# A change to a kernel

A Trainium2 kernel in raw Bass. Each change is traced through the code before it is run; then its result is given, and at the end why.

## The inputs

From the reference program:

~~~python
D_MODEL = 1024
BATCH = 1
SEQ = 512
DEPTH = 2
N_A_LAYERS = DEPTH // 2
N_B_LAYERS = DEPTH - N_A_LAYERS
D_FF = 2816
RMS_EPS = 1e-6
RWKV_HEAD_DIM = 64
RWKV_HEADS = D_MODEL // RWKV_HEAD_DIM
D_DECAY_LORA = 64
D_AAA_LORA = 64
D_MV_LORA = 32
D_GATE_LORA = 64
GN_EPS = 64e-5
DIL_GROUPS = ((128, 1), (512, 4), (2048, 16))
N_GROUPS = len(DIL_GROUPS)
ATTN_HEAD_DIM = 64
ATTN_HEADS = D_MODEL // ATTN_HEAD_DIM
Q_WIDTH = N_GROUPS * ATTN_HEADS * ATTN_HEAD_DIM
NEG_INF = -1e30
kernel_name = "rwkv7_yoco_dilated_macaron"
_drawn_inputs = setup_inputs
def setup_inputs(seed: int = 0) -> dict:
    key = jax.random.key(seed)
    ks = iter(jax.random.split(key, 40))
    f32 = jnp.float32
    D, F, NA, NB = D_MODEL, D_FF, N_A_LAYERS, N_B_LAYERS
    H, N = RWKV_HEADS, RWKV_HEAD_DIM
    def nrm(shape, scale):
        return jax.random.normal(next(ks), shape, f32) * scale
    def gain(shape):
        return 1.0 + nrm(shape, 0.02)
    def unif(shape, lo, hi):
        return jax.random.uniform(next(ks), shape, f32, lo, hi)
    return {
        "x": nrm((BATCH, SEQ, D), 1.0),
        "ffn_norm": gain((DEPTH, 2, D)),
        "ffn_w_in": nrm((DEPTH, 2, D, 2 * F), D ** -0.5),
        "ffn_w_out": nrm((DEPTH, 2, F, D), F ** -0.5),
        "mix_norm": gain((DEPTH, D)),
        "rwkv_mu": unif((NA, 6, D), 0.0, 1.0),
        "rwkv_w_rkv": nrm((NA, 3, D, D), D ** -0.5),
        "rwkv_w0": unif((NA, D), -5.0, -1.0),
        "rwkv_w1": nrm((NA, D, D_DECAY_LORA), D ** -0.5),
        "rwkv_w2": nrm((NA, D_DECAY_LORA, D), 0.1 * D_DECAY_LORA ** -0.5),
        "rwkv_a0": nrm((NA, D), 0.1),
        "rwkv_a1": nrm((NA, D, D_AAA_LORA), D ** -0.5),
        "rwkv_a2": nrm((NA, D_AAA_LORA, D), 0.5 * D_AAA_LORA ** -0.5),
        "rwkv_v0": 1.0 + nrm((NA - 1, D), 0.1),
        "rwkv_v1": nrm((NA - 1, D, D_MV_LORA), D ** -0.5),
        "rwkv_v2": nrm((NA - 1, D_MV_LORA, D), 0.5 * D_MV_LORA ** -0.5),
        "rwkv_g1": nrm((NA, D, D_GATE_LORA), D ** -0.5),
        "rwkv_g2": nrm((NA, D_GATE_LORA, D), D_GATE_LORA ** -0.5),
        "rwkv_k_k": 0.85 + nrm((NA, D), 0.05),
        "rwkv_k_a": 1.0 + nrm((NA, D), 0.05),
        "rwkv_r_k": nrm((NA, H, N), 0.1),
        "rwkv_ln_w": gain((NA, D)),
        "rwkv_ln_b": nrm((NA, D), 0.02),
        "rwkv_w_o": nrm((NA, D, D), D ** -0.5),
        "kv_norm": gain((D,)),
        "w_kv": nrm((D, 2 * Q_WIDTH), D ** -0.5),
        "k_norm": gain((N_GROUPS, ATTN_HEAD_DIM)),
        "attn_w_q": nrm((NB, D, Q_WIDTH), D ** -0.5),
        "q_norm": gain((NB, N_GROUPS, ATTN_HEAD_DIM)),
        "attn_w_o": nrm((NB, ATTN_HEADS * ATTN_HEAD_DIM, D), (ATTN_HEADS * ATTN_HEAD_DIM) ** -0.5),
    }
def setup_inputs(seed=0):
    import zlib
    import numpy as np
    out = dict(_drawn_inputs(seed))
    spreads = {}
    factors = {'ffn_norm': 3.323,
     'mix_norm': 2.884,
     'rwkv_w1': 8.0,
     'rwkv_w2': 8.0,
     'rwkv_k_k': 3.06,
     'rwkv_ln_w': 5.329,
     'rwkv_ln_b': 5.223,
     'kv_norm': 8.0,
     'k_norm': 8.0,
     'q_norm': 8.0}
    for name, (base, spread) in spreads.items():
        noise = np.random.default_rng([zlib.crc32(name.encode()), seed]).standard_normal(out[name].shape)
        drawn = base * np.exp(spread * noise) if base else spread * noise
        out[name] = __import__('jax').numpy.asarray(drawn.astype(out[name].dtype))
    for name, factor in factors.items():
        out[name] = (out[name] * factor).astype(out[name].dtype)
    return out
~~~

## The kernel

This version passes the check below. Parts that the changes do not touch are left out, as marked.

~~~python
from contextlib import ExitStack
import numpy as np
import concourse.bass as bass
from concourse import mybir
F32 = mybir.dt.float32
F32R = mybir.dt.float32r
ALU = mybir.AluOpType
ACT = mybir.ActivationFunctionType
AX = mybir.AxisListType
BF16 = mybir.dt.bfloat16
NEG = -1e30
P = 128
SLOTS = 4
LEAD = SLOTS - 1
CHUNK = 1024
# ... lines 16 to 33 left out
def rwkv_steps(pairs, chunks):
    order = []
    for entry in ORDER.split():
        place, n = entry.split(".")
        at = max(place.find("+"), place.find("-"))
# ... lines 39 to 49 left out
    last = max(steps.index(("s", pairs - 1, chunks - 1)), steps.index(("gp", pairs - 2, 0)),
               steps.index(("ytp", pairs - 2, 0)))
# ... lines 52 to 56 left out
def build(nc, a, out, lo=0, upto=99):
    x_in = a["x"]
    _, T, D = x_in.shape
    KT = D // P
    FF = a["ffn_w_out"].shape[2]
    FT = FF // P
    TB = T // P
    EPS = 1e-6
    GROUPS = FT // 2
    G_CHUNKS = KT // 2
    FFN_CHUNKS = GROUPS * G_CHUNKS + FT
    assert T == 512 and D == 1024 and FT % 2 == 0 and GROUPS % 2 == 1 and (FT - 2) % SLOTS == 0
    ctx = ExitStack()
    with ctx:
        def sb(name, shape, dt=F32):
            return ctx.enter_context(nc.sbuf_tensor(name, shape, dt))
        def sem(name):
            return ctx.enter_context(nc.semaphore(name))
        GN_EPS = 64e-5
        psum = ctx.enter_context(nc.psum_tensor("bank", [P, 8, 512], F32))
        bank = [psum[:, i, :] for i in range(8)]
        def tensors(stack, **shapes):
            return [stack.enter_context(nc.sbuf_tensor(n, [P, *sh], dt)) for n, (sh, dt) in shapes.items()]
        CH, HD = 64, 64
        NC, UNITS = T // CH, 2 * TB
        K_SQ_AT = 3 * KT * P + 32 + KT * (T + 1) + 12 * T
        C2_GAP = K_SQ_AT - 2 * NC * 2 * CH - (5 * T + 4 * NC * (CH + 1) + 5 * CH + 40 + 4 * NC + 2 * NC * CH + T
                                              + NC * CH + 2 * NC * 2 * CH + KT * CH)
        x, w_hi, ident, ones, par, stat, umask, lmask, ident2, head_ind = tensors(
            ctx, x=((KT, T), F32), w_hi=((SLOTS, CHUNK), F32R), ident=((P,), F32), ones=((P,), F32),
            par=((256,), F32), stat=((4, 16), F32), umask=((2, P), F32), lmask=((LEVELS, CH), F32), ident2=((CH,), F32),
            head_ind=((KT, 2 * KT), F32))
        (w_raw,) = tensors(ctx, w_raw=((SLOTS, CHUNK), F32))
        with ExitStack() as c:
# ... lines 91 to 103 stand in the diff
            with ExitStack() as c1:
                lora_wa, lora_g, _, h, mixed, mix_hi, mix_lo, k_sq = tensors(
                    c1, lora_wa=((2, KT, P), F32), lora_g=((KT, P), F32), c1_gap=((32,), F32), h=((KT, T + 1), F32), mixed=((4, T), F32),
                    mix_hi=((4, T), F32R), mix_lo=((4, T), F32R), k_sq=((KT, T), F32))
            with ExitStack() as c2:
                (tw, ta, dec, undec, resets, pcum, yt, ysq, ys, state, decayed, zs, cst, bs, units_k, ktok, inv_u, ln_w, bv,
                 _, ar, sel, ucum, kk, tk, pend) = tensors(
                    c2, tw=((T,), F32), ta=((T,), F32), dec=((NC, CH + 1), F32), undec=((NC, CH + 1), F32),
# ... lines 112 to 122 left out
        NG = a["k_norm"].shape[0]
        HEADS = D // HD
        with ExitStack() as c:
# ... lines 126 to 133 left out
            with ExitStack() as c4:
                stage, raw, raw_sq, group_stat = tensors(
# ... lines 136 to 145 left out
        k_dram = nc.dram_tensor("k_dram", (NG, KT, P, T), F32, kind="Internal").ap()
        v_dram = nc.dram_tensor("v_dram", (NG, TB, P, D), F32, kind="Internal").ap()
        PAR = {}
# ... lines 149 to 163 left out
        for i, (name, _) in enumerate(vectors):
            PAR[name] = i * KT
        ROWS_A = P // KT
        def col(name, k):
            return par[:, PAR[name] + k:PAR[name] + k + 1]
# ... lines 169 to 196 left out
        S = {name: sem(f"rwkv_{name}") for name in EVENTS}
# ... lines 198 to 207 left out
        w_landed = [[sem(f"w_landed{i}_{h}") for h in range(2)] for i in range(SLOTS)]
        w_hi_ready = sem("w_hi_ready")
        w_lo_ready = sem("w_lo_ready")
        w_used = sem("w_used")
# ... lines 212 to 223 left out
        rstd_step = sem("rstd_step")
        squares_spread = sem("squares_spread")
        gate_scaled = sem("gate_scaled")
# ... lines 227 to 232 stand in the diff
        y_turned = sem("y_turned")
        y_ready = sem("y_ready")
# ... lines 235 to 250 stand in the diff
        def plus(const, i, step):
            return const if i is None else i * step + const
        def load_chunk(sp, c, halves, i=None, step=0):
            s = c % SLOTS
            if i is not None or c >= SLOTS:
                sp.wait_ge(w_lo_ready, plus(c - SLOTS + 1, i, step))
            for h, (src, place) in enumerate(halves):
                sp.dma_start(place(w_raw[:, s, :]), src).then_inc(w_landed[s][h], 16)
        def row_halves(src):
            return [(src[:, h * 512:(h + 1) * 512], lambda slot, h=h: slot[:, h * 512:(h + 1) * 512])
                    for h in range(2)]
        def column_halves(srcs):
            return [(src, lambda slot, h=h: slot.rearrange("p (kt n) -> p kt n", kt=2)[:, :, h * 256:(h + 1) * 256])
                    for h, src in enumerate(srcs)]
        def split_hi(act, c, i=None, step=0):
            s = c % SLOTS
            for h in range(2):
                act.wait_ge(w_landed[s][h], plus((c // SLOTS + 1) * 16, i, step * 16 // SLOTS))
            if i is not None or c >= SLOTS:
                act.wait_ge(w_used, plus(c - SLOTS + 1, i, step))
            act.activation(w_hi[:, s, :], w_raw[:, s, :], ACT.Copy).then_inc(w_hi_ready, 1)
        def split_lo(pool, c, i=None, step=0):
            s = c % SLOTS
            pool.wait_ge(w_hi_ready, plus(c + 1, i, step))
            pool.tensor_tensor(w_lo[:, s, :], w_raw[:, s, :], w_hi[:, s, :].bitcast(F32),
                               ALU.subtract).then_inc(w_lo_ready, 1)
        def split_hi_run(act, c, n):
            if n >= 2 * SLOTS:
                with act.Fori(0, n // SLOTS) as i:
                    for u in range(SLOTS):
                        split_hi(act, c + u, i, SLOTS)
                c, n = c + n // SLOTS * SLOTS, n % SLOTS
            for u in range(n):
                split_hi(act, c + u)
        def split_lo_run(pool, c, n):
            if n >= 2 * SLOTS:
                with pool.Fori(0, n // SLOTS) as i:
                    for u in range(SLOTS):
                        split_lo(pool, c + u, i, SLOTS)
                c, n = c + n // SLOTS * SLOTS, n % SLOTS
            for u in range(n):
                split_lo(pool, c + u)
        def products(pe, o, s, w0, x_hi, x_lo, start, stop):
            hi, lo = w_hi[:, s, w0:w0 + P], w_lo[:, s, w0:w0 + P]
            pe.matmul(o, hi, x_hi, start=start, stop=False)
            pe.matmul(o, hi, x_lo, start=False, stop=False)
            return pe.matmul(o, lo, x_hi, start=False, stop=stop)
        def products_turned(pe, o, s, w0, x_hi, x_lo, start, stop):
            hi, lo = w_hi[:, s, w0:w0 + 512], w_lo[:, s, w0:w0 + 512]
# ... lines 300 to 325 left out
                dve.scalar_tensor_tensor(xg_lo[:, m], x[:, m], col(ph["gain"], m), xg_hi[:, m].bitcast(F32),
                                         ALU.mult, ALU.subtract).then_inc(xg_lo_ready, 1)
# ... lines 328 to 355 left out
        def update_act(act, ph, first=0, end=KT):
# ... lines 357 to 372 left out
        def mean_square_pe(pe, ph, b):
# ... lines 374 to 376 left out
            ts = slice(b * P, (b + 1) * P) if b < TB else slice(b - TB, T, TB)
# ... lines 378 to 380 left out
        def spread_squares_pe(pe, ph):
# ... lines 382 to 385 left out
            pe.matmul(bank[7][:, :], ones[:, :], ssq[:, :], start=True, stop=True).then_inc(squares_spread, 1)
        def rstd_dve(dve, ph):
# ... lines 388 to 391 left out
            dve.tensor_scalar(rstd[:, :], bank[7][:, :], 1.0 / D, EPS, ALU.mult, ALU.add).then_inc(rstd_step, 1)
            dve.wait_ge(rstd_step, 2 * n + 1)
            dve.reciprocal(rstd[:, :], rstd[:, :]).then_inc(rstd_step, 1)
        def rstd_act(act, ph):
            act.wait_ge(rstd_step, 2 * (ph["rstd"] + 1))
            act.activation(rstd[:, :], rstd[:, :], ACT.Sqrt).then_inc(rstd_ready, 1)
# ... lines 398 to 402 left out
        def columns_dve(dve, ph):
# ... lines 404 to 406 left out
            dve.tensor_scalar(stat[:, 0, 0:n], bank[7][:, 0:n], 1.0 / D, EPS,
                              ALU.mult, ALU.add).then_inc(var_ready, 1)
            dve.wait_ge(var_ready, st + 1)
            dve.reciprocal(stat[:, 1, 0:n], stat[:, 0, 0:n]).then_inc(inv_ready, 1)
            if ph is not mix0:
                return
            dve.wait_ge(root_ready, st + 1)
            for b in range(TB):
                dve.tensor_scalar(diag[:, b], ident[:, :], stat[:, 2, b:b + 1], None,
                                  ALU.mult).then_inc(diag_ready, 1)
        def columns_act(act, ph):
# ... lines 418 to 525 stand in the diff
                            pe.wait_ge(xg_lo_ready, KT * ph["prep"] + place(ph, k) + 1)
                        for m in range(4):
                            if first and k == 0:
                                pe.wait_ge(x_new, KT * ph["x"] + place(ph, m) + 1)
                            if half == 1 and k == 0 and m == 3:
                                pe.wait_ge(rstd_step, 2 * ph["rstd"] + 1)
                            last = products(pe, bank[4 * half + m][:, :], s, kk * 512 + m * P,
                                            xg_hi[:, k], xg_lo[:, k], k == 0, k == KT - 1)
# ... lines 534 to 570 stand in the diff
            load_chunks(range(1))
            for first, n, v in PAR_LOADS:
                sp.dma_start(par_rows[first % P:first % P + n * KT, first // P, :],
                             v.rearrange("(k p) -> k p", p=P)).then_inc(par_landed, 16)
            for i, v in enumerate((a["k_norm"], a["q_norm"][0])):
                row = PAR_QK - P + i * NG
                for half in range(2):
                    sp.dma_start(par_rows[row:row + NG, 1, half * HD:(half + 1) * HD], v).then_inc(par_landed, 16)
            load_chunks(range(1, G_CHUNKS))
# ... lines 580 to 598 left out
        def start_act(act):
# ... lines 600 to 602 left out
            act.activation(par[:, 0:P], bank[0][:, 0:P], ACT.Copy).then_inc(par_ready, 1)
            act.activation(par[:, P:P + rows_b], bank[1][:, 0:rows_b], ACT.Copy).then_inc(par_ready, 1)
            act.wait_ge(par_ready, 2)
        HD = 64
        PAIRS_H = D // P
        CH = 64
        NC = T // CH
# ... lines 610 to 613 left out
        RING = 4
# ... lines 615 to 954 left out
        LEVEL_BANK = 3
# ... lines 956 to 1199 left out
            done(dve.tensor_tensor(x_even, x_even, level_columns(l, psum[:, LEVEL_BANK:LEVEL_BANK + 2, 0:P]), ALU.add), "xs")
# ... lines 1201 to 1397 left out
            read_work(dve.tensor_tensor(ys[:, :], ys[:, :], work_bank(q, "gate")[:, :], ALU.mult), q, "gate")
# ... lines 1399 to 1523 left out
        COLS = 512
        HALVES = D // COLS
# ... lines 1526 to 1533 left out
        KV_GROUPS = [(kind, g, hf) for gs in ((0,), tuple(range(1, NG))) for kind in "kv" for g in gs for hf in range(HALVES)]
# ... lines 1535 to 1582 left out
                dve.scalar_tensor_tensor(regrouped(xg_lo[:, k]), strided(x[:, k]), col(ph["gain"], k),
                                         regrouped(xg_hi[:, k].bitcast(F32)), ALU.mult, ALU.subtract).then_inc(xg_lo_ready, 1)
# ... lines 1585 to 1754 left out
        UNITS_A = [(q, f, half) for q in range(PAIRS_H) for f in range(2) for half in range(2)]
# ... lines 1756 to 1772 left out
        def attn_consts_dve(dve):
# ... lines 1774 to 1782 left out
            chain(dve.tensor_tensor(masks_f[:, 2].rearrange("p (j r) -> p j r", r=TB),
                                    masks_f[:, 0].rearrange("p (j r) -> p j r", r=TB),
                                    penalty[:, :].unsqueeze(1).to_broadcast([P, P // TB, TB]), ALU.add))
            chain(dve.tensor_copy(ident_bf[:, :], ident[:, :]))
            causal, band, dilated = range(3)
            for i, parts in enumerate([(None, causal, band, causal), (band, causal, band, causal),
                                       (causal, dilated) * 2, (causal, dilated) * 2]):
                for j, part in enumerate(parts):
                    dst = masks_bf[:, i, j * P:(j + 1) * P]
                    chain(dve.memset(dst, NEG) if part is None else dve.tensor_copy(dst, masks_f[:, part]))
# ... lines 1793 to 1799 stand in the diff
                load_wo(sp, ph, j)
            sp.wait_ge(w_used, ph["c0"] + len(Q_GROUPS) * QKV_CHUNKS)
            for q in range(PAIRS_H):
                if q >= 2:
                    sp.wait_ge(pv_done, 4 * (q - 1))
# ... lines 1805 to 1811 stand in the diff
            k, first = j % SLOTS * 2, 0 if j >= SLOTS else COLS
            load_chunk(sp, ph["c0"] + len(Q_GROUPS) * QKV_CHUNKS + j, [
                (a["attn_w_o"][0, (k + kk) * P:(k + kk + 1) * P, first:first + COLS],
                 lambda slot, kk=kk: slot[:, kk * COLS:(kk + 1) * COLS]) for kk in range(2)])
        def score_bank(i, hh):
            return bank[2 * (i % 2) + hh]
# ... lines 1818 to 1825 stand in the diff
                pe.matmul(score_bank(i, hh)[:, :], ident_bf[:, :], masks_bf[:, 2 * f + half], start=True, stop=False)
            for b in (2 * half, 2 * half + 1):
                blk = slice(b * P, (b + 1) * P)
# ... lines 1829 to 1832 left out
                for g, (k0, k1) in parts:
                    at = (b % 2) * 256 + (P if g == 2 or f == 0 and b == 0 else 0)
                    for hh in range(2):
                        rows = slice(hh * HD, (hh + 1) * HD)
# ... lines 1837 to 1839 left out
                        if b % 2 == 1 and g != 1:
                            last.then_inc(scores_done, 1)
        def turn_pe(pe, i):
            for hh in range(2):
                if i >= 1:
                    pe.wait_ge(turn_read[hh], i)
                pe.wait_ge(p_ready, 4 * i + 2 * hh + 2)
# ... lines 1847 to 1850 left out
        def pv_pe(pe, i):
            q, f, half = UNITS_A[i]
            if half == 0:
                if q >= 1:
# ... lines 1855 to 1862 stand in the diff
                b = 2 * half + e
                for kb in range(2):
                    if f == 0 and b == 0 and kb == 0:
                        continue
                    for hh in range(2):
                        cols = slice(hh * HD, (hh + 1) * HD)
# ... lines 1869 to 1871 left out
            last.then_inc(pv_done, 1)
        def spread_weights_pe(pe, q):
            pe.wait_ge(spread_source, 2 * (q + 1))
            if q == 1:
                pe.wait_ge(picked_done, 2 * TB)
            if q >= 2:
                pe.wait_ge(weighted, 3 * (q - 2) + 2)
# ... lines 1879 to 1882 left out
            last.then_inc(w_spread, 1)
        BATCHES = ((0, HEADS - 2, 0, 7), (HEADS - 2, HEADS, 2 * HEADS - 4, 3))
        def convert_pe(pe, n):
# ... lines 1886 to 1889 left out
            last.then_inc(converted, 1)
        def pick_dve(dve, n):
            h0, h1, at, to = BATCHES[n]
            cols = 2 * (h1 - h0)
            dve.wait_ge(converted, n + 1)
# ... lines 1895 to 1898 left out
        def differences_dve(dve, n):
            h0, h1, at, _ = BATCHES[n]
# ... lines 1901 to 1913 left out
        def weights_dve(dve, n):
            h0, h1, at, _ = BATCHES[n]
# ... lines 1916 to 2119 left out
        c, u, p, st, ssqs, cols, rstds, outs, ffns, before = 0, 0, 0, 0, 0, 0, 0, 0, 0, None
        for ph in plan:
# ... lines 2122 to 2152 left out
        CHUNKS = c
# ... lines 2154 to 2200 left out
_INS = ["x", "ffn_norm", "ffn_w_in", "ffn_w_out", "mix_norm", "rwkv_mu", "rwkv_w_rkv", "rwkv_w0", "rwkv_w1",
        "rwkv_w2", "rwkv_a0", "rwkv_a1", "rwkv_a2", "rwkv_g1", "rwkv_g2", "rwkv_k_k", "rwkv_k_a", "rwkv_r_k",
        "rwkv_ln_w", "rwkv_ln_b", "rwkv_w_o", "kv_norm", "w_kv", "k_norm", "attn_w_q", "q_norm", "attn_w_o"]
# ... lines 2204 to 2210 stand in the diff
        args[name] = nc.dram_tensor(f"in_{name}", arrays[f"in_{name}"].shape, F32, kind="ExternalInput").ap()
    out = nc.dram_tensor("out_x", inputs["x"].shape, F32, kind="ExternalOutput").ap()
    build(nc, args, out)
    return run_bass_kernel_spmd(nc, [arrays], core_ids=[0]).results[0]["out_x"]
~~~

## The check

Each version is built for the chip and then run in the instruction-level simulator with its race detector on. The run must end, and the outputs must be finite and agree with the reference within bounds. A version can fail by a data race, a semaphore race, a deadlock, NaN or inf, wrong values, a read of memory that it has not written, or a refusal by the build. The simulator fills memory that was never written with NaN and refuses most reads of bytes that still belong to an earlier tile.

## Change 1, to the kernel above

~~~diff
--- before.py
+++ after.py
@@ -91,13 +91,27 @@
             units_b, inv_g, _, bk, inv_x = tensors(
                 c, units_b=((2, NC, 3 * CH), F32), inv_g=((T // 2,), F32), units_gap=((3 * T // 2,), F32),
                 bk=((2, NC, 2, CH), F32), inv_x=((T,), F32))
-        w_lo, square, ssq, rstd, diag = tensors(
-            ctx, w_lo=((SLOTS, CHUNK), F32R), square=((2, T), F32), ssq=((T,), F32), rstd=((T,), F32),
-            diag=((TB, P), F32))
+        (w_lo,) = tensors(ctx, w_lo=((SLOTS, CHUNK), F32R))
         with ExitStack() as c:
-            xg_hi, xg_lo, hid_hi, hid_lo, gate, up = tensors(
-                c, xg_hi=((KT, T), F32R), xg_lo=((KT, T), F32R), hid_hi=((FT, T), F32R), hid_lo=((FT, T), F32R),
-                gate=((2, T), F32), up=((2, T), F32))
+            (hid_first,) = tensors(c, hid_first=((2, 2, T), F32R))
+        square, ssq, diag, rstd = tensors(
+            ctx, square=((2, T), F32), ssq=((T,), F32), diag=((TB, P), F32), rstd=((T,), F32))
+        HT, KP = T // 2, KT // 2
+        with ExitStack() as c:
+            with ExitStack() as c1:
+                xg_hi, xg_lo = tensors(c1, xg_hi=((KT, T), F32R), xg_lo=((KT, T), F32R))
+            (hid,) = tensors(c, hid=((FT, T), F32))
+            with ExitStack() as c1:
+                xa, xs = tensors(c1, xa=((KP, 2, T), F32), xs=((3, KP, HT), F32))
+            with ExitStack() as c1:
+                (hid_hl,) = tensors(c1, hid_hl=((2, SLOTS, T), F32R))
+            xa_lo, xs_lo, xa_hi, xs_hi = tensors(
+                c, xa_lo=((KP, 2, T), F32R), xs_lo=((3, KP, HT), F32R), xa_hi=((KP, 2, T), F32R), xs_hi=((3, KP, HT), F32R))
+            with ExitStack() as c1:
+                (wt,) = tensors(c1, wt=((SLOTS, 3, 2, P), F32))
+            wt_lo, wt_hi, gate, up, part = tensors(
+                c, wt_lo=((SLOTS, 3, 2, P), F32R), wt_hi=((SLOTS, 3, 2, P), F32R), gate=((2, T), F32), up=((2, T), F32),
+                part=((3, HT), F32))
         with ExitStack() as c:
             x_rows, par_rows = tensors(c, x_rows=((TB, D), F32), par_rows=((2, P), F32))
         with ExitStack() as c:
@@ -227,6 +241,8 @@
         up_scaled = sem("up_scaled")
         silu_done = sem("silu_done")
         hid_done = sem("hid_done")
+        wt_step, wt_ready, wt_last_ready, sums_step, normed_hi_ready, normed_lo_ready = [sem(n) for n in (
+            "wt_step", "wt_ready", "wt_last_ready", "sums_step", "normed_hi_ready", "normed_lo_ready")]
         hid_hi_ready = sem("hid_hi_ready")
         hid_lo_ready = sem("hid_lo_ready")
         out_done = sem("out_done")
@@ -235,16 +251,16 @@
         y_right_ready = sem("y_right_ready")
         y_stored = sem("y_stored")
         stored = [sem(f"stored{i}") for i in range(2)]
-        keys_landed = [[sem(f"keys_landed{i}_{g}") for g in range(3)] for i in range(2)]
-        values_landed = [[sem(f"values_landed{i}_{g}") for g in range(3)] for i in range(2)]
+        keys_landed = [sem(f"keys_landed{i}") for i in range(2)]
+        values_landed = [[sem(f"values_landed{i}_{f}") for f in range(2)] for i in range(2)]
         (staged_even, staged_odd, v_even, v_odd, group_normed, group_turned, group_squared, group_summed,
          group_inv, group_var, group_root, gains_ready, attn_mask_step, attn_const, negmax_ready,
-         scores_done, p_ready, pv_done, converted, merged, exps_ready, weights_ready,
+         scores_done, p_ready, pv_done, converted, merged, exps_ready,
          w_spread, weighted, o_hi_ready, o_lo_ready, spread_source, picked_done) = [sem(n) for n in (
              "staged_even", "staged_odd", "v_even", "v_odd", "group_normed", "group_turned",
              "group_squared", "group_summed", "group_inv", "group_var", "group_root", "gains_ready", "attn_mask_step",
              "attn_const", "negmax_ready", "scores_done", "p_ready", "pv_done", "converted", "merged",
-             "exps_ready", "weights_ready", "w_spread", "weighted", "o_hi_ready", "o_lo_ready", "spread_source", "picked_done")]
+             "exps_ready", "w_spread", "weighted", "o_hi_ready", "o_lo_ready", "spread_source", "picked_done")]
         u_copied = [sem(f"u_copied{f}") for f in range(2)]
         turn_done = [sem(f"turn_done{i}") for i in range(2)]
         turn_read = [sem(f"turn_read{i}") for i in range(2)]
@@ -418,108 +434,288 @@
             n = columns(ph)
             act.wait_ge(inv_ready, ph["cols"] + 1)
             act.activation(stat[:, 2, 0:n], stat[:, 1, 0:n], ACT.Sqrt).then_inc(root_ready, 1)
-        PAIRS = GROUPS // 2
         IN_ORDER = tuple(range(KT))
-        STEP = 2 * G_CHUNKS
-        def peeled(ph):
-            return int(ph["nth"] == 0)
+        PLAIN = 2
+        TILES = FT - 2 * PLAIN
+        WT_CHUNKS = 2 * TILES
+        AHEAD = 6
+        NORMED_STEPS = KT + 4
+        SUMS_STEPS = NORMED_STEPS + 4 * TILES
+        def hid_at(f):
+            return f - AHEAD if f >= AHEAD else f + FT - AHEAD
+        def seven_start(ph):
+            return ph["c0"] + PLAIN * G_CHUNKS
+        def out_start(ph):
+            return seven_start(ph) + WT_CHUNKS
         def ffn_load(sp, ph):
             n, c0 = ph["n"], ph["c0"]
             w_in = a["ffn_w_in"][n // 2, n % 2].rearrange("(kt p) (h n) -> p kt h n", p=P, h=2)
             w_out = a["ffn_w_out"][n // 2, n % 2]
-            def group(c, g, i=None, js=range(G_CHUNKS)):
+            def group(g, js=range(G_CHUNKS)):
                 for j in js:
-                    load_chunk(sp, c + j, column_halves([
-                        w_in[:, 2 * j:2 * j + 2, h, bass.ds(g * 256, 256)] for h in range(2)]), i, STEP)
+                    load_chunk(sp, c0 + g * G_CHUNKS + j, column_halves([
+                        w_in[:, 2 * j:2 * j + 2, h, g * 256:(g + 1) * 256] for h in range(2)]))
             if c0 == 0:
-                start_load(sp, lambda js: group(0, 0, js=js))
+                start_load(sp, lambda js: group(0, js=js))
             if c0 > 0:
-                group(c0, 0)
+                group(0)
             if ph["update"] is None:
                 for gi in range(len(KV_GROUPS) - 2, len(KV_GROUPS)):
                     store_group(sp, plan[KV_PHASE - lo], gi)
-            with sp.Fori(0, PAIRS) as i:
+            for g in range(1, PLAIN):
+                group(g)
+            cs, c1 = seven_start(ph), out_start(ph)
+            with sp.Fori(0, TILES // 2) as i:
                 for u in range(2):
-                    group(c0 + G_CHUNKS * (u + 1), i * 2 + (u + 1), i)
-            c1 = c0 + GROUPS * G_CHUNKS
-            load_chunk(sp, c1, row_halves(w_out[0:P, :]))
-            with sp.Fori(0, (FT - 2) // SLOTS) as i:
+                    for j in range(2):
+                        load_chunk(sp, cs + 2 * u + j, [
+                            (w_in[:, 4 * j:4 * j + 4, h, bass.ds((i * 2 + (u + 2 * PLAIN)) * P, P)],
+                             lambda slot, h=h: slot.rearrange("p (kt g n) -> p kt g n", kt=4, g=2)[:, :, h, :])
+                            for h in range(2)], i, SLOTS)
+            for k in range(SLOTS):
+                load_chunk(sp, c1 + k, row_halves(w_out[(k + AHEAD) * P:(k + AHEAD + 1) * P, :]))
+            with sp.Fori(0, 3) as i:
                 for u in range(SLOTS):
-                    load_chunk(sp, c1 + 1 + u, row_halves(w_out[bass.ds(i * (SLOTS * P) + (1 + u) * P, P), :]), i, SLOTS)
-            load_chunk(sp, c1 + FT - 1, row_halves(w_out[(FT - 1) * P:FT * P, :]))
+                    load_chunk(sp, c1 + SLOTS + u, row_halves(
+                        w_out[bass.ds(i * (SLOTS * P) + (SLOTS + AHEAD + u) * P, P), :]), i, SLOTS)
+            for k in range(4 * SLOTS, FT):
+                f = (k + AHEAD) % FT
+                load_chunk(sp, c1 + k, row_halves(w_out[f * P:(f + 1) * P, :]))
+        def weight_blocks(s):
+            raw = w_raw[:, s, :].rearrange("p (a b g n) -> p a b g n", a=2, b=2, g=2)
+            return raw[:, :, 0, 0, :], raw[:, :, 0, 1, :], raw[:, :, 1, 0, :], raw[:, :, 1, 1, :]
+        def weight_sums(dve, ph, q, i=None):
+            c, at = seven_start(ph) + q, ph["nth"] * WT_CHUNKS + q
+            s = c % SLOTS
+            for h in range(2):
+                dve.wait_ge(w_landed[s][h], plus((c // SLOTS + 1) * 16, i, 16))
+            dve.wait_ge(w_used, plus(c - SLOTS + 1, i, SLOTS))
+            b11, b12, b21, b22 = weight_blocks(s)
+            t1, t2, t4 = (wt[:, s, n] for n in range(3))
+            dve.tensor_tensor(t1, b12, b11, ALU.subtract).then_inc(wt_step, 1)
+            dve.wait_ge(wt_step, plus(2 * at + 1, i, 2 * SLOTS))
+            dve.tensor_tensor(t2, b22, t1, ALU.subtract).then_inc(wt_step, 1)
+            dve.tensor_tensor(b12, b22, b12, ALU.subtract)
+            dve.wait_ge(wt_step, plus(2 * at + 2, i, 2 * SLOTS))
+            dve.tensor_tensor(t4, b21, t2, ALU.subtract).then_inc(wt_ready, 1)
+        def weight_last_lo(dve, ph, q, i=None):
+            c = seven_start(ph) + q
+            s = c % SLOTS
+            dve.wait_ge(w_hi_ready, plus(c + 1, i, SLOTS))
+            dve.tensor_tensor(wt_lo[:, s, 2], wt[:, s, 2], wt_hi[:, s, 2].bitcast(F32), ALU.subtract).then_inc(wt_last_ready, 1)
+        def weight_his(act, ph, q, i=None):
+            c, at = seven_start(ph) + q, ph["nth"] * WT_CHUNKS + q
+            s = c % SLOTS
+            act.wait_ge(wt_ready, plus(at + 1, i, SLOTS))
+            act.wait_ge(w_used, plus(c - SLOTS + 1, i, SLOTS))
+            act.activation(wt_hi[:, s], wt[:, s], ACT.Copy)
+            act.activation(w_hi[:, s, :], w_raw[:, s, :], ACT.Copy).then_inc(w_hi_ready, 1)
+        def weight_los(pool, ph, q, i=None):
+            c = seven_start(ph) + q
+            s = c % SLOTS
+            pool.wait_ge(w_hi_ready, plus(c + 1, i, SLOTS))
+            pool.tensor_tensor(wt_lo[:, s, 0:2], wt[:, s, 0:2], wt_hi[:, s, 0:2].bitcast(F32), ALU.subtract)
+            split_lo(pool, c, i, SLOTS)
+        def normed_dve(dve, ph):
+            for k in range(KT):
+                dve.scalar_tensor_tensor(xa[:, k // 2, k % 2], x[:, k], col(ph["gain"], k), rstd[:, :],
+                                         ALU.mult, ALU.mult).then_inc(sums_step, 1)
+            first, second = slice(0, HT), slice(HT, T)
+            a11, a12, a21, a22 = xa[:, :, 0, first], xa[:, :, 1, first], xa[:, :, 0, second], xa[:, :, 1, second]
+            s1, s2, s4 = (xs[:, n] for n in range(3))
+            at = SUMS_STEPS * ph["nth"] + KT
+            dve.wait_ge(sums_step, at)
+            dve.tensor_tensor(s1, a21, a22, ALU.add).then_inc(sums_step, 1)
+            dve.tensor_tensor(a21, a11, a21, ALU.subtract).then_inc(sums_step, 1)
+            dve.wait_ge(sums_step, at + 1)
+            dve.tensor_tensor(s2, s1, a11, ALU.subtract).then_inc(sums_step, 1)
+            dve.wait_ge(sums_step, at + 3)
+            dve.tensor_tensor(s4, a12, s2, ALU.subtract).then_inc(sums_step, 1)
+        def normed_halves(t):
+            return [t[:, 2 * h:2 * h + 2, e] for e in (1, 0) for h in range(2)]
+        def normed_his(act, ph, part_of):
+            places = list(zip(normed_halves(xa_hi), normed_halves(xa))) + [(xs_hi[:, n], xs[:, n]) for n in range(3)]
+            act.wait_ge(sums_step, SUMS_STEPS * ph["nth"] + NORMED_STEPS)
+            for dst, src in places[part_of]:
+                act.activation(dst, src, ACT.Copy).then_inc(normed_hi_ready, 1)
+        def normed_lo_dve(dve, ph):
+            for n, (dst, src, hi) in enumerate(zip(normed_halves(xa_lo), normed_halves(xa), normed_halves(xa_hi))):
+                dve.wait_ge(normed_hi_ready, 7 * ph["nth"] + n + 1)
+                dve.tensor_tensor(dst, src, hi.bitcast(F32), ALU.subtract).then_inc(normed_lo_ready, 1)
+        def normed_lo_pool(pool, ph):
+            pool.wait_ge(sums_step, SUMS_STEPS * ph["nth"] + NORMED_STEPS)
+            for n in range(3):
+                pool.wait_ge(normed_hi_ready, 7 * ph["nth"] + 5 + n)
+                pool.tensor_tensor(xs_lo[:, n], xs[:, n], xs_hi[:, n].bitcast(F32), ALU.subtract).then_inc(normed_lo_ready, 1)
+        def hid_slot(k):
+            return (hid_first[:, 0, k], hid_first[:, 1, k]) if k < 2 else (hid_hl[:, 0, (k - 2) % SLOTS], hid_hl[:, 1, (k - 2) % SLOTS])
+        def hid_source(k, i=None):
+            return hid[:, k] if i is None else hid[:, bass.ds(plus(k, i, SLOTS), 1), :].rearrange("p a t -> p (a t)")
+        def hid_high(act, ph, k, i=None):
+            base, c1 = ph["nth"] * FT, out_start(ph)
+            act.wait_ge(hid_done, base + min(k + AHEAD + 1, FT) if k < AHEAD else base + FT)
+            if k >= 2:
+                act.wait_ge(w_used, plus(c1 + max(k - SLOTS + 1, 0) if k >= AHEAD else c1, i, SLOTS))
+            act.activation(hid_slot(k)[0], hid_source(k, i), ACT.Copy).then_inc(hid_hi_ready, 1)
+        def hid_low(dve, ph, k, i=None):
+            base = ph["nth"] * FT
+            hi, low = hid_slot(k)
+            dve.wait_ge(hid_hi_ready, plus(base + k + 1, i, SLOTS))
+            dve.tensor_tensor(low, hid_source(k, i), hi.bitcast(F32), ALU.subtract).then_inc(hid_lo_ready, 1)
         def ffn_act(act, ph):
-            n, c0 = ph["n"], ph["c0"]
-            base = ph["nth"] * FT
-            def silus(t, i=None):
-                for f in range(2):
-                    act.wait_ge(gate_scaled, plus(base + t + f + 1, i, 4))
-                    act.activation(gate[:, f], gate[:, f], ACT.Silu).then_inc(silu_done, 1)
-                for f in range(2):
-                    act.wait_ge(hid_done, plus(base + t + f + 1, i, 4))
-                    act.activation(hid_hi[:, bass.ds(plus(t + f, i, 4), 1), :], up[:, f:f + 1, :],
-                                   ACT.Copy).then_inc(hid_hi_ready, 1)
+            c0, base = ph["c0"], ph["nth"] * FT
+            c1 = out_start(ph)
+            def silu(t, i=None):
+                act.wait_ge(gate_scaled, plus(base + t + 1, i, 2))
+                act.activation(gate[:, t % 2], gate[:, t % 2], ACT.Silu).then_inc(silu_done, 1)
+            def step(n, i=None):
+                if 2 * n + 5 < WT_CHUNKS:
+                    weight_his(act, ph, 2 * n + 5, i)
+                else:
+                    split_hi(act, c1 + 2 * n + 5 - WT_CHUNKS)
+                if n < 0:
+                    for t in range(2 * PLAIN - 2, 2 * PLAIN):
+                        silu(t)
+                else:
+                    silu(2 * PLAIN + n, i)
+                if 2 * n + 6 < WT_CHUNKS:
+                    weight_his(act, ph, 2 * n + 6, i)
+                elif 2 * n + 6 - WT_CHUNKS < SLOTS:
+                    split_hi(act, c1 + 2 * n + 6 - WT_CHUNKS)
             if ph["update"] is None:
                 for i in range(2):
                     act.wait_ge(stored[i], 16 * (len(KV_GROUPS) // 2))
-            def two_groups(i=None):
+            for j in range(SLOTS, 2 * SLOTS - 1):
+                split_hi(act, c0 + j)
+            normed_his(act, ph, slice(0, 4))
+            split_hi(act, c0 + 2 * SLOTS - 1)
+            for t in range(2):
+                silu(t)
+            normed_his(act, ph, slice(4, 7))
+            for q in range(3):
+                weight_his(act, ph, q)
+            for n in range(-1, 2):
+                step(n)
+            with act.Fori(0, 6) as i:
                 for u in range(2):
-                    for j in range(G_CHUNKS):
-                        split_hi(act, c0 + SLOTS + G_CHUNKS * u + j, i, STEP)
-                    silus(2 * u, i)
-            if peeled(ph):
-                two_groups()
-            with act.Fori(peeled(ph), PAIRS) as i:
-                two_groups(i)
-            for j in range(G_CHUNKS - 1):
-                split_hi(act, c0 + SLOTS + STEP * PAIRS + j)
-            silus(FT - 2)
-            c1 = c0 + LEAD + GROUPS * G_CHUNKS
-            split_hi_run(act, c1, min(FT, CHUNKS - c1))
+                    step(2 + u, i)
+            for n in range(14, TILES):
+                step(n)
+                if n >= TILES - 2:
+                    hid_high(act, ph, n - TILES + 2)
+            hid_high(act, ph, 2)
+            hid_high(act, ph, 3)
+            for j in range(SLOTS, AHEAD):
+                split_hi(act, c1 + j)
+                hid_high(act, ph, j)
+            with act.Fori(0, 3) as i:
+                for u in range(SLOTS):
+                    split_hi(act, c1 + AHEAD + u, i, SLOTS)
+                    hid_high(act, ph, AHEAD + u, i)
+            for j in range(AHEAD + 3 * SLOTS, FT + LEAD):
+                if c1 + j < CHUNKS:
+                    split_hi(act, c1 + j)
+                if j < FT:
+                    hid_high(act, ph, j)
         def ffn_dve(dve, ph):
-            n, c0 = ph["n"], ph["c0"]
-            base = ph["nth"] * FT
-            def evacuate(t, half, i=None):
-                dve.wait_ge(w_used, plus(c0 + G_CHUNKS * (t // 2 + 1), i, STEP))
+            c0, base = ph["c0"], ph["nth"] * FT
+            cs = seven_start(ph)
+            def times(t, f, dst, i=None):
+                dve.wait_ge(silu_done, plus(base + t + 1, i, 2))
+                dve.wait_ge(up_scaled, plus(base + t + 1, i, 2))
+                dve.tensor_tensor(dst, gate[:, f], up[:, f], ALU.mult).then_inc(hid_done, 1)
+            def plain(g):
+                dve.wait_ge(w_used, c0 + G_CHUNKS * (g + 1))
                 for f in range(2):
-                    dve.tensor_tensor(gate[:, f], bank[4 * half + f][:, :], rstd[:, :],
-                                      ALU.mult).then_inc(gate_scaled, 1)
+                    dve.tensor_tensor(gate[:, f], bank[4 * (g % 2) + f][:, :], rstd[:, :], ALU.mult).then_inc(gate_scaled, 1)
                 for f in range(2):
-                    if i is not None or base + t > 0:
-                        dve.wait_ge(hid_lo_ready, plus(base + t, i, 4))
-                    dve.tensor_tensor(up[:, f], bank[4 * half + 2 + f][:, :], rstd[:, :],
-                                      ALU.mult).then_inc(up_scaled, 1)
+                    dve.tensor_tensor(up[:, f], bank[4 * (g % 2) + 2 + f][:, :], rstd[:, :], ALU.mult).then_inc(up_scaled, 1)
                 for f in range(2):
-                    dve.wait_ge(silu_done, plus(base + t + f + 1, i, 4))
-                    dve.wait_ge(up_scaled, plus(base + t + f + 1, i, 4))
-                    dve.tensor_tensor(up[:, f], gate[:, f], up[:, f], ALU.mult).then_inc(hid_done, 1)
-                for f in range(2):
-                    dve.wait_ge(hid_hi_ready, plus(base + t + f + 1, i, 4))
-                    tile = bass.ds(plus(t + f, i, 4), 1)
-                    dve.tensor_tensor(hid_lo[:, tile, :], up[:, f:f + 1, :], hid_hi[:, tile, :].bitcast(F32),
-                                      ALU.subtract).then_inc(hid_lo_ready, 1)
+                    times(2 * g + f, f, hid[:, hid_at(2 * g + f)])
+            def seven(n, i=None):
+                b, f, t = 4 * (n % 2), n % 2, 2 * PLAIN + n
+                at = SUMS_STEPS * ph["nth"] + NORMED_STEPS + 4 * n
+                first, second = slice(0, HT), slice(HT, T)
+                p1, p2, p3, p4, p5, p6, p7 = [bank[b + k // 2][:, k % 2 * HT:(k % 2 + 1) * HT] for k in range(7)]
+                dve.wait_ge(w_used, plus(cs + 2 * n + 2, i, SLOTS))
+                dve.tensor_copy(part[:, 2], p1).then_inc(sums_step, 1)
+                dve.wait_ge(sums_step, plus(at + 1, i, 8))
+                dve.tensor_tensor(part[:, 0], p6, part[:, 2], ALU.add).then_inc(sums_step, 1)
+                dve.tensor_tensor(gate[:, f, first], p2, part[:, 2], ALU.add)
+                dve.wait_ge(sums_step, plus(at + 2, i, 8))
+                dve.tensor_tensor(part[:, 1], p7, part[:, 0], ALU.add).then_inc(sums_step, 1)
+                dve.tensor_tensor(up[:, f, first], p5, part[:, 0], ALU.add).then_inc(sums_step, 1)
+                dve.wait_ge(sums_step, plus(at + 3, i, 8))
+                dve.tensor_tensor(gate[:, f, second], p4, part[:, 1], ALU.add).then_inc(gate_scaled, 1)
+                dve.tensor_tensor(up[:, f, second], p5, part[:, 1], ALU.add)
+                dve.wait_ge(sums_step, plus(at + 4, i, 8))
+                dve.tensor_tensor(up[:, f, first], p3, up[:, f, first], ALU.add).then_inc(up_scaled, 1)
+                if i is None:
+                    times(t, f, hid[:, hid_at(t)])
+                else:
+                    times(t, f, hid[:, bass.ds(plus(t - AHEAD, i, 2), 1), :].rearrange("p a t -> p (a t)"), i)
+            def step(n, i=None):
+                if 2 * n + 5 < WT_CHUNKS:
+                    weight_sums(dve, ph, 2 * n + 5, i)
+                if 2 * n + 4 < WT_CHUNKS:
+                    weight_last_lo(dve, ph, 2 * n + 4, i)
+                if n < 0:
+                    plain(PLAIN - 1)
+                else:
+                    seven(n, i)
+                if 2 * n + 6 < WT_CHUNKS:
+                    weight_sums(dve, ph, 2 * n + 6, i)
+                if 2 * n + 5 < WT_CHUNKS:
+                    weight_last_lo(dve, ph, 2 * n + 5, i)
             dve.wait_ge(rstd_ready, ph["rstd"] + ph["copied"] + 1)
-            if peeled(ph):
+            if ph["update"] is None:
+                for i in range(2):
+                    dve.wait_ge(stored[i], 16 * (len(KV_GROUPS) // 2))
+            normed_dve(dve, ph)
+            plain(0)
+            weight_sums(dve, ph, 0)
+            normed_lo_dve(dve, ph)
+            weight_last_lo(dve, ph, 0)
+            weight_sums(dve, ph, 1)
+            weight_sums(dve, ph, 2)
+            weight_last_lo(dve, ph, 1)
+            for n in range(-1, 2):
+                step(n)
+            with dve.Fori(0, 6) as i:
                 for u in range(2):
-                    evacuate(2 * u, u)
-            with dve.Fori(peeled(ph), PAIRS) as i:
-                for u in range(2):
-                    evacuate(2 * u, u, i)
-            evacuate(FT - 2, 0)
+                    step(2 + u, i)
+            for n in range(14, TILES):
+                step(n)
+                if n >= TILES - 2:
+                    hid_low(dve, ph, n - TILES + 2)
+            for k in range(2, AHEAD):
+                hid_low(dve, ph, k)
+            with dve.Fori(0, 3) as i:
+                for u in range(SLOTS):
+                    hid_low(dve, ph, AHEAD + u, i)
+            for k in range(AHEAD + 3 * SLOTS, FT):
+                hid_low(dve, ph, k)
         def ffn_pool(pool, ph):
-            c = ph["c0"] + LEAD
-            split_lo_run(pool, c, min(FFN_CHUNKS, CHUNKS - c))
+            for c in range(ph["c0"] + LEAD, seven_start(ph)):
+                split_lo(pool, c)
+            normed_lo_pool(pool, ph)
+            with pool.Fori(0, WT_CHUNKS // SLOTS) as i:
+                for q in range(SLOTS):
+                    weight_los(pool, ph, q, i)
+            c1 = out_start(ph)
+            split_lo_run(pool, c1, min(FT + LEAD, CHUNKS - c1))
         def ffn_pe(pe, ph):
-            n, c0 = ph["n"], ph["c0"]
-            base = ph["nth"] * FT
+            c0, base = ph["c0"], ph["nth"] * FT
+            cs, c1 = seven_start(ph), out_start(ph)
             if ph["update"] is None:
                 pe.wait_ge(v_even, 2 * (KEYS_GROUPS - 1))
                 pe.wait_ge(v_odd, 2 * (KEYS_GROUPS - 1))
-            def group(c, g, half, i=None, first=False):
+            def group(c, g, half, first=False):
                 for j in range(G_CHUNKS):
                     s = (c + j) % SLOTS
-                    pe.wait_ge(w_lo_ready, plus(c + j + 1, i, STEP))
-                    if j == 0 and g > 0 and (i is not None or base + g > 1):
-                        pe.wait_ge(up_scaled, plus(base + 2 * (g - 1), i, 4))
+                    pe.wait_ge(w_lo_ready, c + j + 1)
+                    if j == 0 and g > 0 and base + g > 1:
+                        pe.wait_ge(up_scaled, base + 2 * (g - 1))
                     for kk in range(2):
                         k = 2 * j + kk
                         if first:
@@ -534,37 +730,62 @@
                         if first and ph["stat"] is not None and j == 2 and kk == 0:
                             spread_squares_pe(pe, ph)
                     last.then_inc(w_used, 1)
+            def seven(n, i=None):
+                b = 4 * (n % 2)
+                first, second = slice(0, HT), slice(HT, T)
+                for j in range(2):
+                    c, at = cs + 2 * n + j, ph["nth"] * WT_CHUNKS + 2 * n + j
+                    s = c % SLOTS
+                    pe.wait_ge(w_lo_ready, plus(c + 1, i, SLOTS))
+                    pe.wait_ge(wt_last_ready, plus(at + 1, i, SLOTS))
+                    if j == 0:
+                        if n == 0:
+                            pe.wait_ge(normed_lo_ready, 7 * (ph["nth"] + 1))
+                        pe.wait_ge(up_scaled, base + 2 if n == 0 else plus(base + n + 3, i, 2))
+                    for e in range(2):
+                        k = 2 * j + e
+                        plain_w = [(w_hi[:, s, w0:w0 + P], w_lo[:, s, w0:w0 + P]) for w0 in
+                                   (e * 512, e * 512 + 256, e * 512 + 384, e * 512 + P)]
+                        b11, b21, b22, t3 = plain_w
+                        t1, t2, t4 = [(wt_hi[:, s, w, e], wt_lo[:, s, w, e]) for w in range(3)]
+                        s1, s2, s4 = [(xs_hi[:, w, k], xs_lo[:, w, k]) for w in range(3)]
+                        a11, a12, s3, a22 = [(xa_hi[:, k, o, ts], xa_lo[:, k, o, ts]) for ts in (first, second) for o in range(2)]
+                        for m, ((hi, lo), (x_hi, x_lo)) in enumerate((
+                                (b11, a11), (b21, a12), (b22, s4), (t4, a22), (t1, s1), (t2, s2), (t3, s3))):
+                            o = bank[b + m // 2][:, m % 2 * HT:(m % 2 + 1) * HT]
+                            pe.matmul(o, hi, x_hi, start=k == 0 and m % 2 == 0, stop=False, skip_group_check=True)
+                            pe.matmul(o, hi, x_lo, start=False, stop=False, skip_group_check=True)
+                            last = pe.matmul(o, lo, x_hi, start=False, stop=k == KP - 1, skip_group_check=True)
+                    last.then_inc(w_used, 1)
             group(c0, 0, 0, first=True)
             if ph["update"] is None:
                 pe.wait_ge(v_even, 2 * KEYS_GROUPS)
                 pe.wait_ge(v_odd, 2 * KEYS_GROUPS)
-            if peeled(ph):
+            group(c0 + G_CHUNKS, 1, 1)
+            for n in range(2):
+                seven(n)
+            with pe.Fori(0, TILES // 2 - 1) as i:
                 for u in range(2):
-                    group(c0 + G_CHUNKS * (u + 1), u + 1, 1 - u)
-            with pe.Fori(peeled(ph), PAIRS) as i:
-                for u in range(2):
-                    group(c0 + G_CHUNKS * (u + 1), u + 1, 1 - u, i)
-            c1 = c0 + GROUPS * G_CHUNKS
-            def rows(c, k, order, start=False, stop=False, i=None):
-                s = c % SLOTS
+                    seven(2 + u, i)
+            def rows(k, start=False, stop=False, i=None):
+                c = c1 + k
                 pe.wait_ge(w_lo_ready, plus(c + 1, i, SLOTS))
-                tile = bass.ds(plus(k, i, SLOTS), 1)
-                for m in order:
-                    if start:
-                        pe.wait_ge(up_scaled, base + FT - (2 if m >= 4 else 0))
-                        pe.wait_ge(hid_lo_ready, base + FT - 2)
-                    last = products(pe, bank[m][:, :], s, m * P, hid_hi[:, tile, :], hid_lo[:, tile, :],
-                                    start, stop)
+                pe.wait_ge(hid_lo_ready, plus(base + k + 1, i, SLOTS))
+                hi, low = hid_slot(k)
+                for m in range(KT):
+                    if start and m % 4 == 0:
+                        pe.wait_ge(up_scaled, base + FT - (0 if m >= 4 else 1))
+                    last = products(pe, bank[m][:, :], c % SLOTS, m * P, hi, low, start, stop)
                     if stop and m < KT - 1:
                         last.then_inc(out_done, 1)
                 last.then_inc(w_used, 1)
-            rows(c1, 0, [4, 5, 6, 7, 0, 1, 2, 3], start=True)
-            with pe.Fori(0, (FT - 2) // SLOTS) as i:
+            for k in range(AHEAD):
+                rows(k, start=k == 0)
+            with pe.Fori(0, 3) as i:
                 for u in range(SLOTS):
-                    if u == SLOTS - 1:
-                        pe.wait_ge(hid_lo_ready, base + FT)
-                    rows(c1 + 1 + u, 1 + u, range(KT), i=i)
-            rows(c1 + FT - 1, FT - 1, range(KT), stop=True)
+                    rows(AHEAD + u, i=i)
+            for k in range(AHEAD + 3 * SLOTS, FT):
+                rows(k, stop=k == FT - 1)
         def start_load(sp, load_chunks):
             for b in range(TB):
                 sp.dma_start(x_rows[:, b, :], x_in[0, b * P:(b + 1) * P, :]).then_inc(x_landed[b], 16)
@@ -1793,7 +2014,7 @@
         ATTN_CONSTS = 4 + 16
         def load_keys(sp, q):
             for g in range(NG):
-                sp.dma_start(keys[:, q % 2, g], k_dram[g, q]).then_inc(keys_landed[q % 2][g], 16)
+                sp.dma_start(keys[:, q % 2, g], k_dram[g, q]).then_inc(keys_landed[q % 2], 16)
         def attn_load(sp, ph):
             qkv_load(sp, ph)
             for j in range(SLOTS):
@@ -1805,7 +2026,7 @@
                     load_keys(sp, q)
                 for g in range(NG):
                     sp.dma_start(values[:, q % 2, g], v_dram[g, :, :, q * P:(q + 1) * P].rearrange("b p n -> p b n")
-                                 ).then_inc(values_landed[q % 2][g], 16)
+                                 ).then_inc(values_landed[q % 2][min(g, 1)], 16)
             for j in range(SLOTS, KT):
                 load_wo(sp, ph, j)
         def load_wo(sp, ph, j):
@@ -1818,8 +2039,7 @@
         def scores_pe(pe, i):
             q, f, half = UNITS_A[i]
             if f == 0 and half == 0:
-                for g in range(NG):
-                    pe.wait_ge(keys_landed[q % 2][g], 16 * (q // 2 + 1))
+                pe.wait_ge(keys_landed[q % 2], 16 * NG * (q // 2 + 1))
             for hh in range(2):
                 if i >= 2:
                     pe.wait_ge(p_ready, 4 * (i - 2) + 2 * hh + 2)
@@ -1855,8 +2075,7 @@
                     pe.wait_ge(u_copied[f], q)
                 if i == NU - 2:
                     pe.wait_ge(picked_done, TB)
-                for g in ([0] if f == 0 else [1, 2]):
-                    pe.wait_ge(values_landed[q % 2][g], 16 * (q // 2 + 1))
+                pe.wait_ge(values_landed[q % 2][f], 16 * (1 if f == 0 else 2) * (q // 2 + 1))
             for hh in range(2):
                 pe.wait_ge(turn_read[hh], i + 1)
             for e in range(2):
@@ -2204,7 +2423,7 @@
 def kernel(**inputs):
     import concourse.bacc as bacc
     from concourse.bass_utils import run_bass_kernel_spmd
-    nc = bacc.Bacc("TRN2", target_bir_lowering=False, num_devices=1)
+    nc = bacc.Bacc("TRN2", target_bir_lowering=False, num_devices=1, dynamic_dma_scratch_size=8192)
     arrays, args = {}, {}
     for name in _INS:
         arrays[f"in_{name}"] = np.ascontiguousarray(inputs[name])
~~~

### Trace

**Step 1. Hunks in order.**
- Allocation: `w_lo` stands alone. `hid_first` (8 KiB) lies under `square, ssq, diag`, and `rstd` moves behind `diag`. `hid` lies over `xg_hi, xg_lo`. `xa, xs` and `hid_hl` lie under `xa_lo, xs_lo`; `wt` lies under `wt_lo`. `part` is new.
- Semaphores: six are added. `keys_landed` shrinks to 2, `values_landed` to 4, and `weights_ready` goes.
- FFN: two plain groups, then 18 tiles in seven half-products. The output rows run in rotated order, with hi/lo made late into a ring.
- Attention loads and waits use the merged semaphores.
- `dynamic_dma_scratch_size=8192`.

**Step 2. Does it fit?** In bytes per partition, four 16384 buffers make 65536. The small constants make 4096 plus 256·LEVELS, and square to `rstd` 10240. The FFN part is 45056 + 57344 + 24576 + 8192 + 3072 = 138240. The sum is 218112 + 256·LEVELS.

The old sum was 210944 + 256·LEVELS. The Trainium skill's SBUF page gives 224 KiB active less a 16 KiB descriptor scratch, so about 208 KiB held it and LEVELS ≤ 8. At 8 the new sum is 220160, against roughly 229376 − 8192 = 221184. It fits. Every printed DMA is issued from `sp`, which does not use the software descriptor ring.

**Step 3. Is the algebra right?** `s1=a21+a22`, `s2=s1-a11`, s3 = a11−a21 (in a21's place), `s4=a12-s2`. `t1=b12-b11`, `t2=b22-t1`, t3 = b22−b12 (in b12's place), `t4=b21-t2`.

Gate first = p1+p2. Gate second = p1+p6+p7+p4, where t4 has the opposite of the usual sign, so adding is right. Up first = p1+p6+p5+p3, and up second = p1+p6+p7+p5. These are the Winograd sums.

Slot offsets: the view `(a b g n)` puts b11 at 0, b12 at 128, b21 at 256 and b22 at 384 in each 512. `seven` takes e·512, +256, +384 and +128 as b11, b21, b22, t3. The list over `ts` and `o` unpacks as a11, a12, s3, a22. K tile 4j+2a+b matches xa's k=2j+a and o=b. The values agree.

**Step 4. Two products share one bank.** `start=k == 0 and m % 2 == 0` clears the whole bank's bits. The odd half then finds clear bits on its first matmul and overwrites, with disjoint columns. That is the first idiom the skill's PSUM page allows. Only k=0 starts, and the even product comes first, so no later start destroys a partial sum.

Bank reuse: `seven(0)` waits up_scaled base+2, after plain tiles 0 and 1. `seven(1)` waits base+4. `seven(n)` waits base+n+3, which is tile n+2, the bank's previous user. The increment stands on the last PSUM read (p3). Each DVE instruction has one PSUM input.

**Step 5. Counts in `seven` and the normed part.** Normed gives 8+4 = 12 = NORMED_STEPS. Each tile gives four: copy, part 0, part 1, up first. The loop step 8 is two tiles. `gate` first has no increment, but `gate_scaled` sits on a later instruction of the same strict FIFO engine, and so it is with `up` second. `a21` is rewritten right behind `s1`, which reads it: a write after a read, with no wait between. The reads of results (`s2` after `at + 1`, `s4` after `at + 3`) do wait.

`normed_lo_ready` gets four from DVE and three from Pool; PE waits for all 7.

**Step 6. In-place low parts.** `xa_lo` starts where `xa` did and `xs_lo` where `xs` did, 16 and 12 KiB, element on element. DVE subtracts after `normed_hi_ready` n+1; Pool waits 5+n. The ACT read is thus over. `wt_lo` covers `wt` likewise: Pool handles rows 0:2, DVE row 2, both behind `w_hi_ready`. The next write of `wt[:, s]` waits `w_used` c−3, so PE has left the slot, and PE itself had waited on `w_lo_ready` and `wt_last_ready`.

b12 is rewritten in `w_raw` before `wt_ready`; ACT, then Pool, read after that. The next DMA to the slot waits `w_lo_ready`. No open access remains here.

**Step 7. Chunk bookkeeping.** 8 + 36 + 22 = 66, as before. ACT: c0+4..7, then q 0..2, then 2n+5 and 2n+6. At n=15 the second is 36, which is c1+0; n=16 gives c1+1 and c1+2; n=17 gives c1+3, and 40 is skipped. Then 4, 5, the loop 6..17, then 18..24. The old code also ended at c0+68. Pool: c0+3..7, nine rounds of four, then 25 chunks, ending at the same place.

**Step 8. Could these queues lock?** DVE `plain(0)` needs silu 0. ACT first splits c0+7, which needs w_used c0+4 from group 0. `normed_lo_dve` needs four ACT copies issued before that split. `weight_his(0)` needs `weight_sums(0)`, which comes after `plain(0)`. DVE `step(-1)` sums q=4 after w_used cs+1; `seven(0)` needs normed 7 and last-low 1, both already issued.

Middle: `step(n)` makes lows 2n+4 and 2n+5, so PE has tile n+1's lows (2n+2, 2n+3) from the step before. At n=16 `hid_low(0)` waits ACT's `hid_high(0)`, behind a split of c1+2 that needs w_used c1−1, chunk 34, already fed at n=15. Progress holds.

**Step 9. `hid` and its ring.** Tiles 0..5 go to places 16..21, beyond the 32 KiB of `xg`; tile 6 goes to place 0 only after `seven(2)`, when PE has finished group 1. Row k reads place k, weights (k+6) mod 22: loads 6..9, loop 10..21, then 0..5. Those match.

`hid_hl` covers `xa_lo`, and `hid_high(2)` waits w_used c1, when every seven is done. k=6 reuses slot 0 after c1+3, that is after rows(2). The loop step 4 keeps the slot.

**Step 10. Do old overlaps move?** `hid_first` replaces `square, ssq, diag` after those were consumed; rows 0 and 1 are read before `out_done`. `bk` now covers `diag`, and `inv_x` covers `rstd`; their writers are left out. `lora_wa, lora_g` cover hid places 0..5. The last FFN load waits `w_lo_ready` c1+18, which through split c1+17 implies w_used c1+14, so `hid_low(13)` is over before a later SP load.

The final KV stores are covered by the new DVE waits on `stored`; Pool follows through `sums_step`.

**Step 11. Merged DMA semaphores.** The skill's DMA page warns about transfers sharing a semaphore. Here each wait asks for the full total: 48 per visit, or 16 and 32 for values. The next visit of a slot is issued after `pv_done`, whose PE work had waited for that total. No later transfer can fill an earlier count. Whether `weights_ready` or the removed `hid_hi` occurs in lines left out cannot be seen.

**Step 12. Weighing.** No printed line yields a fault. The riskiest new access is `hid_hl` over `xa_lo`, closed by `act.wait_ge(w_used, ...)` at c1. Remaining doubt lies in the unseen use of `bk`/`diag` and in names dropped. The forecast is a pass.

Verdict before the run: it passes the check (chance of passing: 84 in 100).

### Result

The version passed the check. It also gave the right result on a Trainium2 chip.

## Why change 1 passed

A near version failed with a data race:

~~~text
RaceCondition: Single-core race (core 0)
READ(up) without proper synchronization with prior op WRITE(up) which is DVE instruction #88, but this READ is only synchronized with DVE instructions through #87.
Prior Instruction I-5770 : DVE TensorTensor out=[dt.float32@up_set:[[1024, 128], [1, 256]]] in=[dt.float32@bank_set+1024:[[4096, 128], [1, 256]], dt.float32@part_set:[[768, 128], [1, 256]]] op=AluOpType.add 
Current Instruction I-5774 : DVE TensorTensor out=[dt.float32@up_set:[[1024, 128], [1, 256]]] in=[dt.float32@bank_set+512:[[4096, 128], [1, 256]], dt.float32@up_set:[[1024, 128], [1, 256]]] op=AluOpType.add  update:S[up_scaled]++1
~~~

From that version to this one:

~~~diff
--- before.py
+++ after.py
@@ -441,5 +441,5 @@
         AHEAD = 6
         NORMED_STEPS = KT + 4
-        SUMS_STEPS = NORMED_STEPS + 3 * TILES
+        SUMS_STEPS = NORMED_STEPS + 4 * TILES
         def hid_at(f):
             return f - AHEAD if f >= AHEAD else f + FT - AHEAD
@@ -635,18 +635,19 @@
             def seven(n, i=None):
                 b, f, t = 4 * (n % 2), n % 2, 2 * PLAIN + n
-                at = SUMS_STEPS * ph["nth"] + NORMED_STEPS + 3 * n
+                at = SUMS_STEPS * ph["nth"] + NORMED_STEPS + 4 * n
                 first, second = slice(0, HT), slice(HT, T)
                 p1, p2, p3, p4, p5, p6, p7 = [bank[b + k // 2][:, k % 2 * HT:(k % 2 + 1) * HT] for k in range(7)]
                 dve.wait_ge(w_used, plus(cs + 2 * n + 2, i, SLOTS))
                 dve.tensor_copy(part[:, 2], p1).then_inc(sums_step, 1)
-                dve.wait_ge(sums_step, plus(at + 1, i, 6))
+                dve.wait_ge(sums_step, plus(at + 1, i, 8))
                 dve.tensor_tensor(part[:, 0], p6, part[:, 2], ALU.add).then_inc(sums_step, 1)
                 dve.tensor_tensor(gate[:, f, first], p2, part[:, 2], ALU.add)
-                dve.wait_ge(sums_step, plus(at + 2, i, 6))
+                dve.wait_ge(sums_step, plus(at + 2, i, 8))
                 dve.tensor_tensor(part[:, 1], p7, part[:, 0], ALU.add).then_inc(sums_step, 1)
-                dve.tensor_tensor(up[:, f, first], p5, part[:, 0], ALU.add)
-                dve.wait_ge(sums_step, plus(at + 3, i, 6))
+                dve.tensor_tensor(up[:, f, first], p5, part[:, 0], ALU.add).then_inc(sums_step, 1)
+                dve.wait_ge(sums_step, plus(at + 3, i, 8))
                 dve.tensor_tensor(gate[:, f, second], p4, part[:, 1], ALU.add).then_inc(gate_scaled, 1)
                 dve.tensor_tensor(up[:, f, second], p5, part[:, 1], ALU.add)
+                dve.wait_ge(sums_step, plus(at + 4, i, 8))
                 dve.tensor_tensor(up[:, f, first], p3, up[:, f, first], ALU.add).then_inc(up_scaled, 1)
                 if i is None:
~~~

The easiest place to break was the chain of partial sums in `seven`. `up[:, f, first]` is written as p5 + `part[:, 0]` and later read back in place when p3 is added.

The near version counted three `sums_step` increments a tile: the p1 copy, `part[:, 0]` and `part[:, 1]`. Its last wait, for `at + 3`, was met by `part[:, 1]`, issued just before the `up` write. In the message, I-5770 reads PSUM offset 1024 (p5) and `part`; I-5774 reads offset 512 (p3) and `up`. The read is synchronized "only … through #87", and the write is #88.

This version puts `.then_inc(sums_step, 1)` on that write and waits with `dve.wait_ge(sums_step, plus(at + 4, i, 8))`. `4 * TILES`, `4 * n` and the loop step 8 follow, so the bases stay aligned.

The deciding rule comes from the message: a DVE read-back needs a wait or an explicit drain that covers its writer. The VectorE skill page also says that the pipeline drain does not make a same-engine read-after-write safe, but it reports that one intervening DVE op removed the stale read. Two stood between here, so page and checker part on the near version. Its chip run: not run.

The trace in hindsight. The forecast was right. Step 5 decided the point at issue by its count, "Each tile gives four: copy, part 0, part 1, up first", with loop step 8. It listed `s2` and `s4` among reads that wait, yet never named the `at + 4` wait before the p3 addition, the very line that the near version lacked. Step 12 ranked `hid_hl` over `xa_lo` as riskiest; its closing line holds. Step 2 took the build argument as a smaller scratch carveout and drew LEVELS at most 8 from the old sum's fit; the pass settles that it builds. Steps 10 and 11 rested partly on left-out lines, for the writers of `bk`, `inv_x` and the lora tensors and for `weights_ready`; the result settles those doubts for this check.

To carry over. When a sum is built in place over several VectorE instructions, match each read-back with a wait whose count includes its own writer, and after adding an increment recount the per-tile base and the loop step.
